# A change to a kernel

A Trainium2 kernel in Tile. Each change is traced through the code before it is run; then its result is given, and at the end why.

## The inputs

From the reference program:

~~~python
D_MODEL = 1024
BATCH = 1
SEQ = 256
DEPTH = 2
GRID_W = 64
CTX_LEN = 256
HEAD_DIM = 64
Q_BLOCK = 128
ROPE_THETA = 10000.0
EPS = 1e-6
N_EVEN = (DEPTH + 1) // 2
N_ODD = DEPTH // 2
A_WIDTH = D_MODEL // 2
A_GROUPS = A_WIDTH // HEAD_DIM
CHUNK = 128
B_HEADS = D_MODEL // (4 * HEAD_DIM)
B_WIDTH = B_HEADS * 2 * HEAD_DIM
E_SPLITS = (A_WIDTH, 2 * A_WIDTH, 2 * A_WIDTH + B_WIDTH, 2 * A_WIDTH + 2 * B_WIDTH)
E_IN = 2 * A_WIDTH + 3 * B_WIDTH
C_HEADS = (D_MODEL // 2) // HEAD_DIM
C_KV_HEADS = 2
C_GROUP = C_HEADS // C_KV_HEADS
C_WIDTH = C_HEADS * HEAD_DIM
C_KV_WIDTH = C_KV_HEADS * HEAD_DIM
D_WIDTH = D_MODEL // 2
D_BLOCKS = D_WIDTH // HEAD_DIM
CONV_W = 4
LRU_C = 8.0
O_SPLITS = (C_WIDTH, C_WIDTH + C_KV_WIDTH, C_WIDTH + 2 * C_KV_WIDTH, C_WIDTH + 2 * C_KV_WIDTH + D_WIDTH)
O_IN = C_WIDTH + 2 * C_KV_WIDTH + 2 * D_WIDTH
FFN_DIM = 2816
N_EXPERTS = 8
TOP_K = 2
kernel_name = 'hybrid_diffusion_gmlp_diffattn_gqa_rglru_moe'
~~~

The reference program's inputs, by name, type and shape:

~~~text
x: float32 [1, 256, 1024]
c: float32 [1, 1024]
ctx: float32 [1, 256, 1024]
c_ctx: float32 [1024]
w_mod: float32 [2, 1024, 6144]
b_mod: float32 [2, 6144]
norm_mix_g: float32 [2, 1024]
norm_ffn_g: float32 [2, 1024]
w_out: float32 [2, 1024, 1024]
e_w_in: float32 [1, 1024, 2560]
a_norm_g: float32 [1, 512]
a_ws: float32 [1, 8, 128, 128]
a_bs: float32 [1, 8, 128]
b_qnorm_g: float32 [1, 64]
b_knorm_g: float32 [1, 64]
b_lq1: float32 [1, 64]
b_lk1: float32 [1, 64]
b_lq2: float32 [1, 64]
b_lk2: float32 [1, 64]
b_subln_g: float32 [1, 128]
ffn_w1: float32 [1, 1024, 2816]
ffn_w3: float32 [1, 1024, 2816]
ffn_w2: float32 [1, 2816, 1024]
o_w_in: float32 [1, 1024, 1792]
c_qnorm_g: float32 [1, 64]
c_knorm_g: float32 [1, 64]
d_conv_w: float32 [1, 4, 512]
d_conv_b: float32 [1, 512]
d_wa: float32 [1, 2, 8, 64, 64]
d_ba: float32 [1, 2, 512]
d_wx: float32 [1, 2, 8, 64, 64]
d_bx: float32 [1, 2, 512]
d_lambda: float32 [1, 2, 512]
router_w: float32 [1, 1024, 8]
router_b: float32 [1, 8]
moe_w1: float32 [1, 8, 1024, 2816]
moe_w3: float32 [1, 8, 1024, 2816]
moe_w2: float32 [1, 8, 2816, 1024]
~~~

## The kernel

This version passes the check below. Parts that the changes do not touch are left out, as marked.

~~~python
import math
from collections import deque
from contextlib import ExitStack, nullcontext
import numpy as np
import concourse.bacc as bacc
import concourse.bass as bass
import concourse.tile as tile
from concourse import mybir
from concourse.bass_utils import run_bass_kernel_spmd
F32 = mybir.dt.float32
F32R = mybir.dt.float32r
I32 = mybir.dt.int32
# ... lines 13 to 15 left out
PSUM = bass.MemoryType.PSUM
SP = mybir.EngineType.SP
D = 1024
T = 256
FF = 2816
NE = 8
EPS = 1e-6
GRID_W = 64
LAM_INIT = 0.8 - 0.6 * math.exp(0.0)
C_ID, C_TRI, C_IOTA, C_IOTA2, C_COS, C_SIN, C_Z, C_Z1, C_LOW, C_E, C_CAP = 0, 128, 256, 384, 512, 640, 768, 832, 896, 960, 968
C_N = 976
GROUPS = (1, 5, 3, 3, 3, 2, 2, 2)
CAPS = tuple(32 * g for g in GROUPS)
BUNDLES = (
    (((0, 0),) * 4,),
    (tuple((1, g) for g in range(4)), ((1, 4), (2, 0), (2, 1), (2, 2))),
    (((5, 0), (5, 1), (6, 0), (6, 1)),),
# ... lines 33 to 41 stand in the diff
    c[:, C_ID:C_ID + 128] = np.eye(128)
    c[:, C_TRI:C_TRI + 128] = np.triu(np.ones((128, 128)), 1)
    c[:, C_IOTA:C_IOTA + 128] = np.arange(128)
    c[:, C_IOTA2:C_IOTA2 + 128] = np.arange(128) % 32
    half = 16
    freqs = np.float32(10000.0) ** (-np.arange(half, dtype=np.float32) / np.float32(half))
    t = np.arange(T)
    cos = np.zeros((T, 64), np.float32)
    sin = np.zeros((T, 64), np.float32)
    for a, pos in enumerate((t // GRID_W, t % GRID_W)):
# ... lines 52 to 69 left out
def layout(inputs):
    a = {n: np.ascontiguousarray(np.asarray(v)) for n, v in inputs.items()}
    wr = a["router_w"][0].reshape(8, 128, NE).transpose(1, 0, 2).reshape(128, 64)
    vec = np.concatenate([a[n].reshape(-1, 128).T for n, _ in SMALL] + [wr], axis=1)
# ... lines 74 to 77 left out
    gone = [n for n, _ in SMALL if n != "norm_ffn_g"] + ["router_w"]
    return {**{n: v for n, v in a.items() if n not in gone}, "vec": np.ascontiguousarray(vec), "brow": brow, "cst": shape_constants()}
FILL = dict(
    k0=((0, 6),), v0=((0, 8),), va0=((0, 7),), ua0=((0, 9), (0, 4), (0, 5)), out0=(),
# ... lines 82 to 85 left out
class Net:
    def __init__(self, tc, I, out):
        self.tc, self.nc, self.I, self.out = tc, tc.nc, I, out
# ... lines 89 to 91 left out
        self.ring = deque()
        self.eidx = None
        self.share = self.after = None
        self.tasks = []
        self.plan, self.pos = [], 0
    def spawn(self, gen, delay=0):
        task = [delay, gen]
        self.tasks.append(task)
        if delay <= 0:
            self.advance(task)
# ... lines 102 to 106 left out
    def pump(self, n=1):
        for _ in range(n):
# ... lines 109 to 112 left out
    def drain(self):
        while self.tasks:
            self.pump()
    def pool(self, name, bufs=1, **k):
        return self.tc.tile_pool(name=name, bufs=bufs, reuse_waits="tile", **k)
    def ps(self, name="ps"):
        return self.pp.tile([128, 512], F32, tag="ps", name=name)
    def row(self, name="row", dt=F32):
        return self.rp.tile([128, 512], dt, tag="row", name=name)
    def split(self, hi, lo, src):
        a = self.nc.scalar.activation(hi, src, AF.Copy)
        return a.ins, self.nc.vector.tensor_tensor(lo, src, hi, op=ALU.subtract).ins
    def extra_weights(self, pool, raw, split, last=None):
        if pool is None:
            self.ring = deque(x for x in self.ring if x[0] is self.wp)
            self.xw = None
        else:
            self.ring.extendleft([(pool, "raw", raw)] * raw)
            self.xw = (pool, raw, split)
        self.xend = 1 << 30 if last is None else 1 + max(i for i, w in enumerate(self.plan) if w["key"] == last)
    def wtile(self, kind, dt):
        if kind == "raw":
            pool, tag, bufs = self.ring[0]
            self.ring.rotate(-1)
            return pool.tile([128, 2048], dt, tag=tag, name="raw", bufs=bufs)
        more = 0 if self.xw is None else self.xw[2]
        i = self.cnt[kind] = self.cnt.get(kind, -1) + 1
        own = i % (2 + more) < 2
        return (self.wp if own else self.xw[0]).tile([128, 2048], dt, tag=kind, name=kind, bufs=2 if own else more)
    def plan_w(self, key, src, shape, split=True, late=False):
        parts = src if isinstance(src, list) else [(0, 128, src)]
        self.plan.append(dict(key=key, parts=parts, shape=shape, split=split, late=late, raw=None, hl=None))
    def ahead(self, raws=None, splits=None):
        more = self.xw or (None, 0, 0)
        raws = len(self.ring) if raws is None else raws
        splits = 1 + more[2] if splits is None else splits
        end = self.pos + raws if self.xw is None else min(self.pos + raws, self.xend)
        for w in self.plan[self.pos:end]:
            if w["late"] and self.eidx is None:
                break
            if w["raw"] is None:
                a, b = w["shape"]
                w["raw"] = self.wtile("raw", F32)[:, 0:a * b].rearrange("p (a b) -> p a b", a=a)
                for p0, p1, src in w["parts"]:
                    self.load = self.nc.sync.dma_start(w["raw"][p0:p1], src() if callable(src) else src)
            if w["split"] and splits > 0:
                splits -= 1
                if w["hl"] is None:
                    a, b = w["shape"]
                    hi, lo = (self.wtile(k, F32R)[:, 0:a * b].rearrange("p (a b) -> p a b", a=a) for k in ("whi", "wlo"))
                    nc, raw = self.nc, w["raw"]
                    nc.scalar.activation(hi, raw, AF.Copy)
                    n = 0 if self.share is None else int(self.share * b) // 32 * 32
                    nc.vector.tensor_tensor(lo[:, :, n:], raw[:, :, n:], hi[:, :, n:], op=ALU.subtract)
                    if n:
                        nc.gpsimd.tensor_tensor(lo[:, :, :n], raw[:, :, :n], hi[:, :, :n], op=ALU.subtract)
                    w["hl"] = (hi, lo)
    def W(self, key):
        w = self.plan[self.pos]
        assert w["key"] == key, (w["key"], key)
        self.ahead(None, 1 if w["split"] else 0)
        self.pos += 1
        self.last = w["raw"]
        return w["hl"] if w["split"] else w["raw"]
    def mm3(self, o, lh, ll, rh, rl, start, stop):
        mm = self.nc.tensor.matmul
        mm(o, lh, rh, start=start, stop=False)
        mm(o, lh, rl, start=False, stop=False)
        mm(o, ll, rh, start=False, stop=stop)
    def powm(self, out, ss, n):
        g = self.nc.gpsimd
        g.tensor_scalar(out, ss, 1.0 / n, EPS, op0=ALU.mult, op1=ALU.add)
        g.tensor_tensor(out, out, self.mhalf[:, 0:out.shape[-1]] if len(out.shape) == 2 else self.mhalf, op=ALU.pow)
    def setup(self):
        nc, I, es = self.nc, self.I, self.es
# ... lines 188 to 190 left out
        self.ring.extend([(self.wp, "raw", 3)] * 3)
        self.mp = es.enter_context(self.pool("small", bufs=2))
        self.dp = es.enter_context(self.pool("dram", space=bass.MemoryType.DRAM))
        self.pp = es.enter_context(self.pool("psum", bufs=8, space=PSUM))
        cp = self.cp
        vec = cp.tile([128, I["vec"].shape[1]], F32, name="vec")
        nc.sync.dma_start(vec, I["vec"])
        self.ahead(2, 0)
# ... lines 199 to 201 left out
        self.ident = cst[:, C_ID:C_ID + 128]
        X = self.xp.tile([128, 4, D], F32, name="X")
        self.X = X
        for b in range(4):
            nc.sync.dma_start(X[:, b], I["ctx" if b > 1 else "x"][0, (b % 2) * 128:(b % 2 + 1) * 128])
# ... lines 207 to 212 left out
        self.rows = ExitStack()
        self.rp = self.rows.enter_context(self.pool("rows", bufs=11, side="right"))
        self.hs = ExitStack()
# ... lines 216 to 271 left out
        nc, I, cp, cst = self.nc, self.I, self.cp, self.cst
# ... lines 273 to 304 left out
    def mod_chunk(self, l, ci, delay=1):
        nc, I = self.nc, self.I
        s, half = ci // 2, ci % 2
        ps = self.ps("pmod")
        for h in range(2):
            raw = self.W(("mod", l, ci, h))
            for k in range(4):
                nc.tensor.matmul(ps[k * 32:k * 32 + 32], self.cv[:, h * 4 + k], raw[:, k], start=h == 0, stop=h == 1,
                                 tile_position=(0, 32 * k))
# ... lines 314 to 343 left out
    def mod_vec(self, p, l, ci, delay):
        v = self.nc.vector
        s, half = ci // 2, ci % 2
        acc = [p.tile([128, 512], F32, tag="macc", name="macc", bufs=4) for _ in range(1 if l == 1 and s > 1 else 2)]
# ... lines 348 to 403 left out
    def rms(self, b, scratch):
        nc = self.nc
        ss = self.mp.tile([128, 2], F32, tag="ss", name="ss", bufs=8)
# ... lines 407 to 416 left out
    def norm_T(self, l, which, b, xn, k4):
        nc = self.nc
        ks = slice(k4 * 4, k4 * 4 + 4)
# ... lines 420 to 424 left out
        pt = self.ps("ptn")
# ... lines 426 to 438 left out
    def norm_block(self, l, which, b, ready=None):
# ... lines 440 to 446 left out
    def until(self, cond):
        while not cond():
            self.pump()
# ... lines 450 to 453 left out
    def rows_half(self, key, h, ps, blocks, n, w=None):
        nk = 2048 // n
        hi, lo = self.W((key, h)) if w is None else w
        for k in range(nk):
            kk = h * nk + k
            for i, b in enumerate(blocks):
                bs = slice(b * 128, (b + 1) * 128)
# ... lines 461 to 466 left out
        ps = [self.ps() for _ in blocks]
# ... lines 468 to 470 left out
    def rows_pairs(self, key, done):
        w = [self.W((key, 0)), self.W((key, 1))]
        for p in range(2):
            ps = [self.ps() for _ in range(2)]
            for kk in range(8):
                hi, lo = w[kk // 4]
                for i in range(2):
                    bs = slice((p * 2 + i) * 128, (p * 2 + i + 1) * 128)
# ... lines 479 to 484 left out
    def head_norm_rope(self, ps, nh, tabs, b, perm=False):
# ... lines 486 to 488 left out
        ss = self.mp.tile([128, 8], F32, tag="hss", name="hss", bufs=4)[:, 0:nh]
# ... lines 490 to 492 left out
        nc.vector.tensor_reduce(ss, v3(t1), axis=AX.X, op=ALU.add)
        self.powm(rs, ss, 64)
        if perm:
            src = ps.rearrange("p (n g d) -> p n g d", n=2, d=64)
            dst = qn.rearrange("p (g n d) -> p n g d", n=2, d=64)
# ... lines 498 to 517 left out
        nc.scalar.activation(out, ps, AF.Copy, scale=0.5)
# ... lines 519 to 524 left out
        self.nc.vector.tensor_tensor(lo, ps, hi, op=ALU.subtract)
# ... lines 526 to 530 left out
    def out_proj(self, l, y_tile, yT, blocks, halves, gates, done):
        nc = self.nc
        order = [h * 4 + k for h in halves for k in range(4)]
# ... lines 534 to 539 left out
        def mm(kk, b, ps, w):
            bs = slice(b * 128, (b + 1) * 128)
            self.mm3(ps, yT[0][:, kk, bs], yT[1][:, kk, bs], w[0][:, kk % 4], w[1][:, kk % 4], kk == order[0], kk == order[-1])
        y_tile(order[0])
        y_tile(order[1])
        ps = [self.ps() for _ in blocks]
# ... lines 546 to 575 left out
    def attend0(self, b, h, po, qT, kT, v, yb):
# ... lines 577 to 579 left out
        Ps, ss = [], []
        for c in range(2):
# ... lines 582 to 584 left out
            P = self.row("P")
# ... lines 586 to 594 left out
        pt = self.ps("pt")
        for kb in range(nk // 128):
            nc.tensor.transpose(pt[:, kb * 128:(kb + 1) * 128], Ps[0][:, kb * 128:(kb + 1) * 128], self.ident)
        PT = self.row("PT")
# ... lines 599 to 612 left out
        nc.vector.tensor_tensor(v3(yb), v3(po), r4.unsqueeze(2).broadcast_to([128, 4, 128]), op=ALU.mult)
        nc.gpsimd.tensor_tensor(v3(yb), v3(yb), self.sub.unsqueeze(1).broadcast_to([128, 4, 128]), op=ALU.mult)
    def startup(self, mp):
        nc = self.nc
        X4 = range(4)
        with self.pool("start") as p:
# ... lines 619 to 621 left out
            def turn(b, xn):
                for k4 in range(2):
# ... lines 624 to 626 left out
                    dst = xT[:, k4 * 4:k4 * 4 + 4, b * 128:(b + 1) * 128]
# ... lines 628 to 632 left out
            def modulate(k4):
                ks = slice(k4 * 4, k4 * 4 + 4)
# ... lines 635 to 638 left out
                for k in range(k4 * 4, k4 * 4 + 4):
# ... lines 640 to 643 left out
                    last = self.split(self.hT[0][:, k], self.hT[1][:, k], t)
# ... lines 645 to 658 left out
            last = modulate(0)
# ... lines 660 to 663 left out
            last = modulate(1)
# ... lines 665 to 669 left out
    def layer0_mixer(self):
        nc, I = self.nc, self.I
# ... lines 672 to 675 left out
        ps = self.startup(p)
        with self.pool("mix0b") as p:
# ... lines 678 to 683 left out
            ready = set()
# ... lines 685 to 705 left out
            def attention():
                while len(ready) < 8:
                    yield 1
                for b in X4:
                    po = self.ps("po")
# ... lines 711 to 714 left out
            gated = set()
            def va_block(b, ps):
# ... lines 717 to 719 left out
                ss = self.mp.tile([128, 1], F32, tag="ss", name="ss", bufs=8)
# ... lines 721 to 738 left out
            def gmlp():
                while len(gated) < 8:
                    yield 1
                for g2 in range(4):
                    pm = self.ps("pm")
                    for i in range(2):
                        g = g2 * 2 + i
                        gs = slice(g * 64, (g + 1) * 64)
                        o = pm[:, i * 256:(i + 1) * 256].rearrange("p (b d) -> p b d", b=4)
                        nc.tensor.matmul(o, wsT[:, g], vg[:, :, gs], start=True, stop=True)
                        bs = self.col[:, self.o_a_bs + g:self.o_a_bs + g + 1]
# ... lines 750 to 769 left out
    def plan_ffn(self):
        I = self.I
        last = FF // 256 - 1
# ... lines 773 to 783 left out
    def ffn0(self):
        nc = self.nc
        with self.pool("ffn") as p, self.pool("ffnw") as wx:
            Y = p.tile([128, 4, D], F32, name="Y")
            self.extra_weights(wx, 2, 0, ("ffn_w2", FF // 256 - 1))
            last = FF // 256 - 1
            def hidden(c):
# ... lines 791 to 794 left out
                po = {(f, m): self.ps("ph") for f in range(2) for m in range(2)} if c == 0 else {}
# ... lines 796 to 818 left out
            def down(cs, gs):
                ws = [self.W(("ffn_w2", c)) for c in cs]
                steps = [(g, w, f) for g, w in zip(gs, ws) for f in range(2)]
                for b2 in range(2):
                    py = {(b, n): self.ps("py") for b in (0, 1) for n in (0, 1)}
                    for i, ((gh, gl), w, f) in enumerate(steps):
                        for b in range(2):
                            bs = slice((b2 * 2 + b) * 128, (b2 * 2 + b + 1) * 128)
# ... lines 827 to 861 left out
        for m, dst in enumerate((rs, ivs)):
# ... lines 863 to 905 left out
    def attend1(self, b, g, po, S, qT, kT, v, yr):
        nc = self.nc
        Ps = []
        for n in range(2):
# ... lines 910 to 912 left out
            P = self.row("P")
# ... lines 914 to 917 left out
        for n in range(2):
            pt = self.ps("pt")
            for kb in range(4):
                nc.tensor.transpose(pt[:, kb * 128:(kb + 1) * 128], Ps[n][:, kb * 128:(kb + 1) * 128], self.ident)
            PT = self.row("PT")
# ... lines 923 to 945 left out
    def layer1_mixer(self, p, yr):
        nc, I = self.nc, self.I
# ... lines 948 to 952 left out
        ready = self.ready
        with ExitStack() as es:
# ... lines 955 to 967 left out
            As = (xd, self.X[:, 2:4].rearrange("p b (h n) -> p (b h) n", n=512))
            self.until(lambda: {0, 1} <= ready)
            def q_block(b, ps):
# ... lines 971 to 973 left out
                for g in range(4):
                    nc.tensor.transpose(pt[:, g * 128:(g + 1) * 128], o[:, g * 128:(g + 1) * 128], self.ident)
                nc.scalar.activation(qT[:, :, b * 128:(b + 1) * 128], pt.rearrange("p (g t) -> p g t", g=4), AF.Copy)
                ready.add(("q", b))
            def q_proj():
                ps = self.rows_proj("q", range(2), 512)
                for b in range(2):
                    self.spawn(q_block(b, ps[b]), 2 * b)
            def kv_block(b, ps):
                nc.scalar.activation(v[:, b], ps[:, 128:256], AF.Copy)
# ... lines 984 to 986 left out
                nc.tensor.transpose(pt[:, 0:128], o, self.ident)
                nc.vector.tensor_copy(kT[:, b * 128:(b + 1) * 128], pt[:, 0:128])
                ready.add(("k", b))
            def kv_proj():
                hi, lo = self.W(("kv", 0))
                for pair in range(2):
                    self.until(lambda: {2 * pair, 2 * pair + 1} <= ready)
                    ps = [self.ps() for _ in range(2)]
                    for k in range(8):
                        for i in range(2):
                            bs = slice((pair * 2 + i) * 128, (pair * 2 + i + 1) * 128)
                            self.mm3(ps[i][:, 0:256], self.hT[0][:, k, bs], self.hT[1][:, k, bs], hi[:, k], lo[:, k], k == 0, k == 7)
                        if k % 2 == 1:
                            self.pump()
                        if k == 3 and pair == 0:
                            self.ahead()
                    for i in range(2):
                        self.spawn(kv_block(pair * 2 + i, ps[i]), 2 * i)
            def attention():
                while not all((n, b) in ready for n in "qk" for b in range(2 if n == "q" else 4)):
                    yield 1
                for b in range(2):
                    po = self.ps("po")
                    S = self.mp.tile([128, 8], F32, tag="ssum8", name="ssum8", bufs=2)
                    for g in range(4):
                        self.spawn(self.attend1(b, g, po, S, qT, kT, v, yr))
# ... lines 1013 to 1020 left out
            def xr_proj():
                for c in range(2):
                    hi, lo = self.W(("xr", c))
                    for f in range(2):
# ... lines 1025 to 1027 left out
                        for k in range(8):
# ... lines 1029 to 1031 left out
                            if k == 3 and f == 0:
                                self.ahead()
                        conv(t, ps)
                        self.spawn(self.lru_tile(t, bd, xd, rs, ivs, As), 5)
                        if t == 2:
                            self.spawn(attention())
            def gate_tile(t, ps):
                yield from self.gelu(gate[:, t], ps)
                ready.add(("gate", t))
            def gate_proj():
                for c in range(2):
                    hi, lo = self.W(("g", c))
                    for f in range(2):
                        cs = slice(f * 128, (f + 1) * 128)
                        ps = self.ps()
                        for k in range(8):
# ... lines 1048 to 1050 left out
                            if k == 3 and f == 0:
                                self.ahead()
                        self.spawn(gate_tile(c * 2 + f, ps[:, 0:256]))
# ... lines 1054 to 1056 left out
            self.spawn(self.lru(R, rs, ivs, As, gate, yr))
            xr_proj()
            gate_proj()
            self.hs.close()
            self.drain()
    def moe_consts(self, p):
        nc, v = self.nc, self.nc.vector
        AB = p.tile([128, 2, 8], F32, name="AB")
        self.BA = p.tile([128, 2, D], F32, tag="xt", name="BA", bufs=1)
        for i in range(2):
            self.mod_wide(None, 1, 3 + i, out=self.BA[:, i], col=AB[:, i])
        for half in range(2):
            gr = self.row("gr")
# ... lines 1070 to 1079 left out
        v.tensor_reduce(sb, wb.rearrange("p k e -> p e k"), axis=AX.X, op=ALU.add)
# ... lines 1081 to 1083 left out
        self.ss = p.tile([128, 2, 2], F32, name="ssr")
# ... lines 1085 to 1088 left out
    def ranks(self, t, out, x, n):
        v = self.nc.vector
        m = x.shape[1]
# ... lines 1092 to 1096 left out
        v.tensor_tensor(eq, a, b, op=ALU.is_equal)
        v.tensor_tensor(eq, eq, low.unsqueeze(1).broadcast_to([128, m, n, n]), op=ALU.mult)
        v.tensor_tensor(gt, gt, eq, op=ALU.add)
        v.tensor_reduce(out, gt, axis=AX.X, op=ALU.add)
    def moe_norm(self, b, c):
        nc, v = self.nc, self.nc.vector
        cs = slice(c * 512, (c + 1) * 512)
        x, hr = self.X[:, b], self.X[:, 2 + b]
        B2, A2 = self.BA[:, 0], self.BA[:, 1]
        nc.scalar.activation(self.row("sq"), x[:, cs], AF.Square, accum_out=self.ss[:, b, c:c + 1])
        if c:
            rs = self.mp.tile([128, 1], F32, tag="rs", name="rs", bufs=8)
            nc.gpsimd.tensor_tensor(rs, self.ss[:, b, 0:1], self.ss[:, b, 1:2], op=ALU.add)
            self.powm(rs, rs, D)
        yield 1 if c else 3 + b
        pt = self.ps("pth")
        for k in range(4):
            nc.tensor.transpose(pt[:, k * 128:(k + 1) * 128], x[:, (c * 4 + k) * 128:(c * 4 + k + 1) * 128], self.ident)
        xT = self.row("xT")
        nc.scalar.activation(xT, pt, AF.Copy)
        (v if c else nc.gpsimd).tensor_tensor(hr[:, cs], x[:, cs], A2[:, cs], op=ALU.mult)
# ... lines 1118 to 1123 left out
            v.tensor_tensor(self.lb, pb[:, 0:8], self.rb, op=ALU.add)
        pl = self.pl[b][:, 0:8]
        for k in range(4):
            nc.tensor.matmul(pl, xT[:, k * 128:(k + 1) * 128], self.wrA[:, c * 4 + k], start=c + k == 0, stop=c * 4 + k == 7)
        if c:
            v.scalar_tensor_tensor(self.lg[:, b], pl, rs, self.lb, op0=ALU.mult, op1=ALU.add)
            rank = self.rt.tile([128, 1, 8], F32, name=f"rank{b}")
            self.ranks(self.rt, rank, self.lg[:, b:b + 1], 8)
            last = v.tensor_scalar(self.V[:, 4 + b], rank[:, 0], 1.5, None, op0=ALU.is_lt)
            with self.tc.issue_after(last.ins):
# ... lines 1134 to 1145 stand in the diff
        nc.tensor.matmul(pc[:, 16:24], self.ones, sel[:, 0], start=True, stop=False)
        nc.tensor.matmul(pc[:, 16:24], tri, sel[:, 1], start=False, stop=True)
        nc.tensor.matmul(pc[:, 0:8], self.ones, sel[:, 0], start=True, stop=False)
        nc.tensor.matmul(pc[:, 0:8], self.ones, sel[:, 1], start=False, stop=True)
        v.tensor_copy(V[:, 1:4], pc[:, 0:24].rearrange("p (a e) -> p a e", a=3))
        self.slot = p.tile([128, 2, 8], F32, name="slot")
        S = p.tile([128, 8, 8], F32, name="S")
        def slots(r, src):
            v.scalar_tensor_tensor(self.slot[:, :, r], src[:, 2:4, r], 1.0, src[:, 4:6, r], op0=ALU.add, op1=ALU.mult)
            v.tensor_scalar(self.slot[:, :, r], self.slot[:, :, r], -1.0, None, op0=ALU.add)
# ... lines 1156 to 1160 left out
        R = p.tile([128, 7, 7], F32, tag="eq8", name="R", bufs=1)
        v.tensor_tensor(R, rk.broadcast_to([128, 7, 7]), cst[:, C_E:C_E + 7].unsqueeze(2).broadcast_to([128, 7, 7]), op=ALU.is_equal)
        def order(n, dst, src):
            VR = self.row("VR")[:, 0:n * 49].rearrange("p (n a b) -> p n a b", n=n, a=7)
            v.tensor_tensor(VR, src[:, :, 1:8].unsqueeze(2).broadcast_to([128, n, 7, 7]), R.unsqueeze(1).broadcast_to([128, n, 7, 7]), op=ALU.mult)
            v.tensor_copy(dst[:, :, 0:1], src[:, :, 0:1])
            v.tensor_reduce(dst[:, :, 1:8], VR, axis=AX.X, op=ALU.add)
        order(6, S[:, 0:6], V)
# ... lines 1169 to 1174 left out
        v.tensor_reduce(over[:, 0:1], over, axis=AX.X, op=ALU.max)
        v.tensor_copy(ints[:, 16:17], over[:, 0:1])
        self.ints = ints
        slots(slice(1, 8), S)
        mx = t.tile([128, 2], F32, name="mx")
        b8 = lambda a: a.unsqueeze(2).broadcast_to([128, 2, 8])
        v.tensor_reduce(mx, lg, axis=AX.X, op=ALU.max)
        v.tensor_tensor(lg, lg, b8(mx), op=ALU.subtract)
        nc.scalar.activation(lg, lg, AF.Exp)
        v.tensor_tensor(lg, lg, sel, op=ALU.mult)
        v.tensor_reduce(mx, lg, axis=AX.X, op=ALU.add)
        v.reciprocal(mx, mx)
# ... lines 1187 to 1199 stand in the diff
        with self.tc.issue_after(self.after) if self.after is not None else nullcontext():
# ... lines 1201 to 1248 stand in the diff
            return w[:, rows, cols].rearrange("o (k p) f -> p (o k) f", p=128)
        return src
    @staticmethod
    def moe_steps(order):
        return [(b, order[:i].count(b)) for i, b in enumerate(order)]
    @staticmethod
    def moe_phases(n):
        yield "up", 0, 0
        yield "up", 0, 1
# ... lines 1258 to 1263 left out
    def experts_of(bundle):
        return sorted({r for quad in bundle for r, _ in quad})
    def plan_moe(self, tag, bundles, order):
        steps = self.moe_steps(order)
        for kind, t, m in self.moe_phases(len(steps)):
            bundle = bundles[steps[t][0]]
            c0, n = CHUNKS[steps[t][1]]
            for i in range(4 if kind == "up" else n // 256):
                for r in self.experts_of(bundle):
                    if kind == "up":
                        src = self.moe_src(("moe_w1", "moe_w3")[m], r, slice(i * 256, (i + 1) * 256), slice(c0, c0 + n))
                        self.plan_w((tag, kind, t, m, i, r), src, (2, n), False, r > 0)
# ... lines 1276 to 1295 stand in the diff
            m = min(n // 2, 512)
            return [slice(c, c + m) for c in range(0, n, m)]
        def places(quad, n):
            return n // 8 if is_alone(quad) else 128
        def product(bundle, quad, out, lhs, w, cs, first, last):
            n = cs.stop - cs.start
            if len(self.experts_of(bundle)) == 1:
                mm(out[:, 0:n], lhs, w[quad[0][0]][:, cs], start=first, stop=last)
                return
            for s, (r, _) in enumerate(quad):
                ss = slice(s * 32, s * 32 + 32)
                mm(out[ss, 0:n], lhs[:, ss], w[r][:, cs], start=first, stop=last, tile_position=(0, s * 32))
        def product_alone(out, lhs, w, n, first, last):
            for s in range(n // 256):
                mm(out[s * 32:s * 32 + 32, 0:256], lhs, w[:, s * 256:(s + 1) * 256], start=first, stop=last, tile_position=(0, s * 32))
        def up(t, m):
            b, c = steps[t]
            n = CHUNKS[c][1]
            bundle = bundles[b]
            ph = [[self.ps("ph") for _ in parts(quad, n)] for quad in bundle]
            for i in range(4):
                w = {r: self.W((tag, "up", t, m, i, r)) for r in self.experts_of(bundle)}
                for k in range(2):
                    kk = i * 2 + k
                    wk = {r: x[:, k] for r, x in w.items()}
                    for q, quad in enumerate(bundle):
                        lhs = ready[b][q][0][:, kk]
                        if is_alone(quad):
                            product_alone(ph[q][0], lhs, wk[quad[0][0]], n, kk == 0, kk == 7)
                        else:
                            for h, cs in enumerate(parts(quad, n)):
                                product(bundle, quad, ph[q][h], lhs, wk, cs, kk == 0, kk == 7)
                        self.pump()
                self.ahead()
            if m == 0:
                st[t] = [[p.tile([128, 512], F32, tag="silu", name="silu", bufs=4) for _ in x] for x in ph]
            for q, quad in enumerate(bundle):
                for h, cs in enumerate(parts(quad, n)):
                    ps, wd = slice(0, places(quad, n)), cs.stop - cs.start
                    s, o = st[t][q][h][ps, 0:wd], ph[q][h][ps, 0:wd]
# ... lines 1336 to 1339 left out
        def turn(t):
            b, c = steps[t]
            n = CHUNKS[c][1]
            hid = []
            for q, quad in enumerate(bundles[b]):
                g = p.tile([128, 8, 128], F32, tag="gt", name="gt", bufs=2)
                m = places(quad, n)
                for h, cs in enumerate(parts(quad, n)):
                    pt = self.ps("ptg")
                    nf = (cs.stop - cs.start) // 128
                    for f in range(nf):
                        nc.tensor.transpose(pt[:, f * m:(f + 1) * m], st[t][q][h][0:m, f * 128:(f + 1) * 128], self.ident[0:m, 0:m])
                    dst = g[:, h * nf:(h + 1) * nf, 0:m]
                    src = pt[:, 0:nf * m].rearrange("p (f t) -> p f t", f=nf)
                    if h:
                        v.tensor_copy(dst, src)
                    else:
                        nc.scalar.activation(dst, src, AF.Copy)
                    yield 1
                hid.append(g)
            st[t] = hid
        def gated(b, q, y, cs, ps=slice(0, 128)):
            gs = ready[b][q][2]
            return v.scalar_tensor_tensor(y[0], y[1], gs[ps], self.G2[ps, cs], op0=ALU.mult, op1=ALU.mult)
        def scatter(b, ys, h):
            for b2 in range(2):
                po = self.ps("po")
                for q, y in enumerate(ys):
                    PT = ready[b][q][1][:, b2]
                    for i, x in enumerate(y):
                        one = PT if x.dtype == F32R else PT.bitcast(F32)
                        mm(po, one, x, start=q + i == 0, stop=q + 1 == len(ys) and i + 1 == len(y))
# ... lines 1372 to 1393 stand in the diff
                ys = []
                for q in range(len(bundle)):
                    y = acc[b][q][:, cs]
                    gated(b, q, (y, y), cs)
                    hi, lo = self.row("yh", F32R), self.row("yl", F32R)
                    self.split(hi, lo, y)
                    ys.append((hi, lo))
                yield 2
                yield from scatter(b, ys, h)
        def down(t, final):
            b, c = steps[t]
            n = CHUNKS[c][1]
            bundle = bundles[b]
            py = [[self.ps("py") for _ in parts(quad, D)] for quad in bundle]
            ni = n // 256
            for i in range(ni):
                w = {r: self.W((tag, "down", t, 0, i, r)) for r in self.experts_of(bundle)}
                for hs in ((0,), (1,)) if i == ni - 1 else ((0, 1),):
                    for f in range(2):
# ... lines 1413 to 1415 left out
                        for q, quad in enumerate(bundle):
                            g = st[t][q]
                            if is_alone(quad):
                                if 0 in hs:
                                    s = ff // 2 * 32
                                    product_alone(py[q][0], g[:, ff % 2, s:s + 32], wf[quad[0][0]], D, a, z)
                            else:
                                for h in hs:
                                    product(bundle, quad, py[q][h], g[:, ff], wf, parts(quad, D)[h], a, z)
                            self.pump()
                self.ahead()
            if final:
# ... lines 1428 to 1434 stand in the diff
                    y, o = acc[b][q][:, cs], py[q][h][:, 0:cs.stop - cs.start]
                    if c == 0:
                        nc.scalar.activation(y, o, AF.Copy)
# ... lines 1438 to 1443 stand in the diff
                for q in range(len(py)):
                    y = p.tile([128, 512], F32, tag="silu", name="yend", bufs=4)
# ... lines 1446 to 1514 stand in the diff
                cs = slice(m * 512, (m + 1) * 512)
                self.nc.sync.dma_start(self.out[0, b * 128:(b + 1) * 128, cs], self.X[:, b, cs])
    def build(self):
        nc, I = self.nc, self.I
        w = I["e_w_in"][0]
        self.plan_mod((0, 0))
        self.plan_rows("q0", w[:, 1024:1536], 512)
        q1 = self.plan.pop()
        self.plan_mod((0, 2), (0, 1), (0, 3))
        self.plan.append(q1)
        for nm, c0 in (("k0", 1536), ("v0", 2048), ("va0", 512), ("ua0", 0)):
# ... lines 1526 to 1532 left out
        self.plan_moe(0, BUNDLES, ORDER)
        self.setup()
        self.ready0, self.ready = set(), set()
# ... lines 1536 to 1539 left out
        with self.pool("yr", bufs=4) as yp:
            yr = [yp.tile([128, 512], F32, tag="row", name="yr") for _ in range(4)]
# ... lines 1542 to 1544 left out
            with self.pool("moea") as p, self.pool("ga1") as gp, self.pool("moew") as wx:
                self.pa = p
                self.rows.close()
                self.rp = self.rows.enter_context(self.pool("rows1", bufs=7, side="right"))
                with self.pool("yT1", side="right") as yp1:
                    yT = [yp1.tile([128, 8, 256], F32R, name="y1" + s) for s in "hl"]
                    self.extra_weights(wx, EXTRA, 0)
# ... lines 1552 to 1554 left out
                    def y_tile(t):
                        if t < 4:
                            pt = self.ps()[:, 0:256]
                            for b in range(2):
                                nc.tensor.transpose(pt[:, b * 128:(b + 1) * 128], yr[b][:, t * 128:(t + 1) * 128], self.ident)
# ... lines 1560 to 1562 left out
                    self.out_proj(1, y_tile, yT, range(2), (1, 0), G, lambda b, c: self.spawn(self.moe_norm(b, c)))
                    self.drain()
                self.rows.close()
# ... lines 1566 to 1570 left out
def kernel(**inputs):
    arrs = layout(inputs)
    nc = bacc.Bacc("TRN2", target_bir_lowering=False, num_devices=1)
    I = {n: nc.dram_tensor(f"in_{n}_dram", a.shape, mybir.dt.from_np(a.dtype), kind="ExternalInput").ap() for n, a in arrs.items()}
    out = nc.dram_tensor("out_0_dram", (1, T, D), F32, kind="ExternalOutput").ap()
# ... lines 1576 to 1579 left out
~~~

## The check

Each version is built for the chip and then run in the instruction-level simulator with its race detector on. The run must end, and the outputs must be finite and agree with the reference within bounds. A version can fail by a data race, a semaphore race, a deadlock, NaN or inf, wrong values, a read of memory that it has not written, or a refusal by the build. The simulator fills memory that was never written with NaN and refuses most reads of bytes that still belong to an earlier tile. Tile gives a tile its slot at its first write; tiles of one tag take their slots in the order in which the code first writes them, while other ready work may be reordered; a deadlock over slots is found when the kernel is built. The race detector takes semaphore waits and drains, with what follows from them, as order. Queue order serves between TensorE's matmuls and transposes, except in the row-tile case below; on another engine it does not order a compute instruction's write after an earlier compute instruction's read, whatever the distance. It also counts as data races, when nothing orders them, two engines on one PSUM bank and 32-partition quadrant, reads included; two matmuls from different row tiles of one tiling mode into one bank and quadrant; and two Pool instructions in which different Q7 cores both read or both write the same 16 partitions, the cores being counted from each operand's start partition. A wait on an engine's compute instruction covers its earlier compute instructions. Most reads of SBUF or PSUM bytes last written under another tensor's name are refused, padding included.

## Change 1, to the kernel above

~~~diff
--- before.py
+++ after.py
@@ -33,9 +33,10 @@
     (((3, 0), (3, 1), (3, 2), (4, 0)), ((4, 1), (4, 2), (7, 0), (7, 1))),
 )
 LEFT = (7, 3, 5, 3, 1, 2, 1, 1)
-EXTRA = 6
+EXTRA = 4
 CHUNKS = ((0, 1024), (1024, 1024), (2048, 768))
-ORDER = (0, 0, 1, 2, 0, 1, 2, 1, 2, 3, 3, 3)
+ORDER = (0, 3, 1, 0, 3, 1, 2, 2, 1, 3, 2, 0)
+GATHERS = ((3,), (1, 2))
 LRU_GROUPS = ((0, 1), (2, 3))
 def shape_constants():
     c = np.zeros((128, C_N), np.float32)
@@ -1134,12 +1135,16 @@
                 for h in range(2):
                     hs = slice(h * 512, (h + 1) * 512)
                     v.scalar_tensor_tensor(hr[:, hs], hr[:, hs], rs, B2[:, hs], op0=ALU.mult, op1=ALU.add)
+            if b == 0:
+                self.hd = self.dp.tile([T, D], F32, name="dramh")
+            nc.scalar.dma_start(self.hd[b * 128:(b + 1) * 128], hr)
     def route(self, p, t, first):
         nc, v = self.nc, self.nc.vector
         cst = self.cst
         lg, V = self.lg, self.V
         gate = t.tile([128, 2, 8], F32, name="gate")
         sel = V[:, 4:6]
+        self.gate_s = None
         tri = cst[:, C_TRI:C_TRI + 128]
         pc = self.ps()
         nc.tensor.matmul(pc[:, 8:16], tri, sel[:, 0], start=True, stop=True)
@@ -1187,13 +1192,14 @@
         v.tensor_tensor(gate, lg, b8(mx), op=ALU.mult)
         order(2, S[:, 6:8], gate)
         self.gate_s = S[:, 6:8]
-    def dispatch(self, p, quad, X, out):
+    def dispatch(self, p, quads, Xs, outs, done=None):
         nc, v = self.nc, self.nc.vector
-        alone = quad[0] == quad[1]
-        P = p.tile([128, 2, 128], F32R, tag="P1h", name="P1h", bufs=2)
+        alone = quads[0][0] == quads[0][1]
+        width = 128 * len(quads)
+        P = [self.row("P", F32R)[:, 0:width] for _ in range(2)]
         runs = []
-        for s, (r, g) in enumerate(quad):
-            if runs and runs[-1][0] == r:
+        for s, (r, g) in enumerate(x for quad in quads for x in quad):
+            if runs and runs[-1][0] == r and (alone or runs[-1][1] + runs[-1][3] == 32 * g) and 32 * s % 128:
                 runs[-1][3] += 32
             else:
                 runs.append([r, 32 * g, 32 * s, 32])
@@ -1201,48 +1207,50 @@
             for r, base, c, n in runs:
                 iota = self.cst[:, (C_IOTA2 if alone else C_IOTA):][:, 0:n]
                 for b in range(2):
-                    v.tensor_scalar(P[:, b, c:c + n], iota, float(base), self.slot[:, b, r:r + 1], op0=ALU.add, op1=ALU.is_equal)
+                    v.tensor_scalar(P[b][:, c:c + n], iota, float(base), self.slot[:, b, r:r + 1], op0=ALU.add, op1=ALU.is_equal)
         yield 1
-        rows = []
-        for m in range(2):
+        n = 32 if alone else width
+        each = min(8, 512 // n)
+        for k0 in range(0, 8, each):
             pg = self.ps("pg")
-            for i, (src, b) in enumerate(((self.hh, 0), (self.hl, 0), (self.hh, 1), (self.hl, 1))):
-                nc.tensor.matmul(pg, P[:, b], src[:, b, m * 512:(m + 1) * 512], start=i == 0, stop=i == 3)
-            g = self.row("g")
-            if m:
-                v.tensor_copy(g, pg)
+            for k in range(each):
+                o = pg[:, k * n:(k + 1) * n]
+                ks = slice((k0 + k) * 128, (k0 + k + 1) * 128)
+                for i, (src, b) in enumerate(((self.hh, 0), (self.hl, 0), (self.hh, 1), (self.hl, 1))):
+                    nc.tensor.matmul(o, src[:, b, ks], P[b][:, 0:n], start=i == 0, stop=i == 3)
+            m = n // len(quads)
+            for q, X in enumerate(Xs):
+                dst = X[:, k0:k0 + each]
+                src = pg[:, 0:each * n].rearrange("p (k t) -> p k t", k=each)[:, :, q * m:(q + 1) * m]
+                if (k0 // each + q) % 2:
+                    v.tensor_copy(dst, src)
+                else:
+                    nc.scalar.activation(dst, src, AF.Copy)
+            yield 1
+        if done is not None:
+            done()
+        while self.gate_s is None:
+            yield 1
+        for q, (quad, X, out) in enumerate(zip(quads, Xs, outs)):
+            pt = self.ps("ptd")
+            qs = slice(q * 128, (q + 1) * 128)
+            for b in range(2):
+                nc.tensor.transpose(pt[:, b * 128:(b + 1) * 128], P[b][:, qs].bitcast(F32), self.ident)
+            for b in range(2):
+                nc.tensor.matmul(pt[:, 256:264], P[b][:, qs].bitcast(F32), self.gate_s[:, b], start=b == 0, stop=b == 1)
+            PT = p.tile([128, 2, 128], F32R, tag="PT1h", name="PT1h", bufs=6)
+            gs = p.tile([128, 1], F32, tag="gs", name="gs", bufs=6)
+            v.tensor_copy(PT, pt[:, 0:256].rearrange("p (b t) -> p b t", b=2))
+            if len({r for r, _ in quad}) == 1:
+                after = v.tensor_copy(gs, pt[:, 256 + quad[0][0]:257 + quad[0][0]])
             else:
-                nc.scalar.activation(g, pg, AF.Copy)
-            rows.append(g)
-        yield 1
-        for m in range(2):
-            pg = self.ps("pgt")
-            for k in range(4):
-                nc.tensor.transpose(pg[:, k * 128:(k + 1) * 128], rows[m][:, k * 128:(k + 1) * 128], self.ident)
-            dst = X[:, m * 4:m * 4 + 4]
-            src = pg.rearrange("p (k t) -> p k t", k=4)[:, :, 0:dst.shape[2]]
-            if m:
-                v.tensor_copy(dst, src)
-            else:
-                nc.scalar.activation(dst, src, AF.Copy)
-        yield 1
-        pt = self.ps("ptd")
-        for b in range(2):
-            nc.tensor.transpose(pt[:, b * 128:(b + 1) * 128], P[:, b].bitcast(F32), self.ident)
-        for b in range(2):
-            nc.tensor.matmul(pt[:, 256:264], P[:, b].bitcast(F32), self.gate_s[:, b], start=b == 0, stop=b == 1)
-        PT = p.tile([128, 2, 128], F32R, tag="PT1h", name="PT1h", bufs=6)
-        gs = p.tile([128, 1], F32, tag="gs", name="gs", bufs=6)
-        v.tensor_copy(PT, pt[:, 0:256].rearrange("p (b t) -> p b t", b=2))
-        if len(runs) == 1:
-            after = v.tensor_copy(gs, pt[:, 256 + runs[0][0]:257 + runs[0][0]])
-        else:
-            for s, (r, _) in enumerate(quad):
-                ss = slice(s * 32, s * 32 + 32)
-                after = v.tensor_copy(gs[ss], pt[ss, 256 + r:257 + r])
-        if self.after is None:
-            self.after = after.ins
-        out.append((X, PT, gs))
+                for s, (r, _) in enumerate(quad):
+                    ss = slice(s * 32, s * 32 + 32)
+                    after = v.tensor_copy(gs[ss], pt[ss, 256 + r:257 + r])
+            if self.after is None:
+                self.after = after.ins
+            out.append((X, PT, gs))
+            yield 1
     def moe_src(self, nm, r, rows, cols):
         def src():
             w = self.I[nm][0, 0:1] if r == 0 else self.I[nm][0, bass.ds(self.eidx[r], 1)]
@@ -1276,20 +1284,13 @@
                     else:
                         src = self.moe_src("moe_w2", r, slice(c0 + i * 256, c0 + (i + 1) * 256), slice(0, D))
                         self.plan_w((tag, kind, t, m, i, r), src, (2, D), False, r > 0)
-    def experts(self, p, tag, bundles, order, started=None):
+    def experts(self, p, tag, bundles, order, ready):
         nc, v = self.nc, self.nc.vector
         mm = nc.tensor.matmul
         steps = self.moe_steps(order)
-        ready = {0: started} if started is not None else {}
-        acc, st = {}, {}
+        acc, st, turns = {}, {}, []
         def is_alone(quad):
             return quad[0] == quad[1]
-        def start(b):
-            ready[b] = []
-            n = len(bundles[b])
-            X = self.pa.tile([128, n, 8, 128], F32, tag="xt" if n > 1 else "xq", name="xt", bufs=1)
-            for q, quad in enumerate(bundles[b]):
-                self.spawn(self.dispatch(p, quad, X[:, q], ready[b]))
         def parts(quad, n):
             if is_alone(quad):
                 return [slice(0, 256)]
@@ -1372,22 +1373,30 @@
                 x = self.X[:, b2, h * 512:(h + 1) * 512]
                 v.tensor_tensor(x, x, po, op=ALU.add)
                 yield 1
+        def in_turn(gen):
+            while turns:
+                yield 1
+            turns.append(gen)
+            yield from gen
+            turns.clear()
+        def scatter_alone(PT, y):
+            for b2 in range(2):
+                for h in range(2):
+                    po = self.ps("po")
+                    for i in range(2):
+                        ss = slice((2 * h + i) * 32, (2 * h + i) * 32 + 32)
+                        mm(po[:, i * 256:(i + 1) * 256], PT[ss, b2].bitcast(F32), y[ss], start=True, stop=True, tile_position=(ss.start, 0))
+                    x = self.X[:, b2, h * 512:(h + 1) * 512]
+                    v.tensor_tensor(x, x, po, op=ALU.add)
+                yield 1
         def finish(b):
             bundle = bundles[b]
             for q, quad in enumerate(bundle):
                 if is_alone(quad):
-                    y, PT = acc[b][q], ready[b][q][1]
-                    for s in range(4):
-                        ss = slice(s * 32, s * 32 + 32)
-                        gated(b, q, (y[ss], y[ss]), slice(s * 256, s * 256 + 256), ss)
+                    y = acc[b][q]
+                    v.scalar_tensor_tensor(y, y, ready[b][q][2], self.G2q, op0=ALU.mult, op1=ALU.mult)
                     yield 2
-                    for b2 in range(2):
-                        for s in range(4):
-                            ss, cs = slice(s * 32, s * 32 + 32), slice(s * 256, s * 256 + 256)
-                            po = self.ps("po")[:, 0:256]
-                            mm(po, PT[ss, b2].bitcast(F32), y[ss], start=True, stop=True, tile_position=(s * 32, 0))
-                            v.tensor_tensor(self.X[:, b2, cs], self.X[:, b2, cs], po, op=ALU.add)
-                        yield 1
+                    yield from scatter_alone(ready[b][q][1], y)
                     return
             for h in range(2):
                 cs = slice(h * 512, h * 512 + 512)
@@ -1428,7 +1437,7 @@
                 return py
             if c == 0:
                 acc[b] = [p.tile([128, 256], F32, tag="yq", name="yacc", bufs=1) if is_alone(quad) else
-                          self.X[:, 2 + q] if b == 1 else p.tile([128, D], F32, tag="yacc", name="yacc", bufs=2)
+                          self.X[:, 2 + q] if b == 1 else p.tile([128, D], F32, tag="yacc", name="yacc", bufs=3)
                           for q, quad in enumerate(bundle)]
             for q, quad in enumerate(bundle):
                 for h, cs in enumerate(parts(quad, D)):
@@ -1438,6 +1447,11 @@
                     else:
                         v.tensor_tensor(y, y, o, op=ALU.add)
         def end(b, py):
+            if is_alone(bundles[b][0]):
+                y = p.tile([128, 256], F32, tag="yq", name="yend", bufs=1)
+                v.scalar_tensor_tensor(y, py[0][0][:, 0:256], ready[b][0][2], self.G2q, op0=ALU.mult, op1=ALU.mult)
+                yield from scatter_alone(ready[b][0][1], y)
+                return
             for h in range(2):
                 cs = slice(h * 512, h * 512 + 512)
                 ys = []
@@ -1446,69 +1460,91 @@
                     gated(b, q, (y, py[q][h]), cs)
                     ys.append((y,))
                 yield from scatter(b, ys, h)
-        def begin(i):
-            if i < len(steps) and steps[i][1] == 0 and steps[i][0] not in ready:
-                start(steps[i][0])
-        begin(0)
         n = len(steps)
         for kind, t, m in self.moe_phases(n):
             b, c = steps[t]
             if kind == "up":
                 if m == 0:
-                    if c == 0:
-                        self.until(lambda: len(ready[b]) == len(bundles[b]))
-                    begin(t + 1)
+                    self.until(lambda: len(ready[b]) == len(bundles[b]))
                 up(t, m)
                 if m == 1:
                     self.spawn(turn(t), 1)
             else:
                 self.until(lambda: not isinstance(st[t][0], list))
                 if t == n - 1:
-                    self.spawn(finish(b))
+                    self.spawn(in_turn(finish(b)))
                 py = down(t, t == n - 1)
                 if t == n - 1:
                     self.drain()
                     for _ in end(b, py):
                         pass
                 elif c == len(CHUNKS) - 1 and t < n - 1:
-                    self.spawn(finish(b))
+                    self.spawn(in_turn(finish(b)))
         self.drain()
     def moe(self, gp):
         nc = self.nc
         self.ring.extendleft([(self.wp, kind, 2) for kind in ("whi", "wlo") for _ in range(2)])
         self.ahead()
         with self.pool("moeb") as p:
-            self.hh = p.tile([128, 2, D], F32R, name="hh")
-            self.hl = p.tile([128, 2, D], F32R, name="hl")
-            for b in range(2):
-                nc.scalar.activation(self.hh[:, b], self.X[:, 2 + b], AF.Copy)
-                for h in range(2):
-                    hs = slice(h * 512, (h + 1) * 512)
-                    last = (nc.vector if b else nc.gpsimd).tensor_tensor(self.hl[:, b, hs], self.X[:, 2 + b, hs], self.hh[:, b, hs].bitcast(F32), op=ALU.subtract)
-            zero = []
+            self.split_rows(p)
+            ready = {b: [] for b in range(len(BUNDLES))}
             def gate2():
                 yield 16
                 self.G2, = self.mod_wide(gp, 1, 5)
+                self.G2q = self.pa.tile([128, 256], F32, name="G2q")
+                for i in range(4):
+                    ss = slice(i * 32, i * 32 + 32)
+                    nc.gpsimd.tensor_copy(self.G2q[ss], self.G2[ss, i * 256:(i + 1) * 256])
             def first():
                 X = self.pa.tile([128, 8, 32], F32, tag="xa", name="xa")
-                self.spawn(self.dispatch(p, BUNDLES[0][0], X, zero))
+                self.spawn(self.dispatch(p, BUNDLES[0], [X], [ready[0]]))
+            def gathered():
+                self.ring.extendleft([(p, "hl", 1), (p, "hh", 1)])
             with self.pool("route") as t:
                 self.route(self.pa, t, first)
+            self.ahead()
+            tiles = {}
+            for i, bs in enumerate(GATHERS):
+                for b in bs:
+                    n = len(BUNDLES[b])
+                    X = self.pa.tile([128, n, 8, 128], F32, tag="xq" if n == 1 else f"xt{i or ''}", name="xt", bufs=1)
+                    tiles[b] = [X[:, q] for q in range(n)]
+            def gathers():
+                for i, bs in enumerate(GATHERS):
+                    quads, Xs, outs = ([f(b, q) for b in bs for q in range(len(BUNDLES[b]))] for f in
+                                       (lambda b, q: BUNDLES[b][q], lambda b, q: tiles[b][q], lambda b, q: ready[b]))
+                    yield from self.dispatch(p, quads, Xs, outs, gathered if i == len(GATHERS) - 1 else None)
+            self.spawn(gathers())
             self.spawn(gate2())
-            self.ahead()
-            self.experts(p, 0, BUNDLES, ORDER, zero)
+            self.experts(p, 0, BUNDLES, ORDER, ready)
             self.store()
             any_over = nc.values_load(self.ints[0:1, 16:17], min_val=0, max_val=1)
             with self.tc.If(any_over > 0):
+                self.ring = deque(x for x in self.ring if x[0] is not p)
+                for b in range(2):
+                    nc.sync.dma_start(self.X[:, 2 + b], self.hd[b * 128:(b + 1) * 128])
+                self.split_rows(p)
                 for r in range(NE):
                     over = nc.values_load(self.ints[0:1, 8 + r:9 + r], min_val=0, max_val=1)
                     with self.tc.If(over > 0):
-                        bundles = (tuple(tuple((r, g + j) for j in range(4)) for g in range(GROUPS[r], GROUPS[r] + LEFT[r], 4)),)
+                        quads = tuple(tuple((r, g + j) for j in range(4)) for g in range(GROUPS[r], GROUPS[r] + LEFT[r], 4))
                         self.after = None
-                        self.plan_moe(1 + r, bundles, (0,) * 3)
-                        self.experts(p, 1 + r, bundles, (0,) * 3)
+                        ready = {0: []}
+                        X = self.pa.tile([128, len(quads), 8, 128], F32, tag="xt", name="xt", bufs=1)
+                        self.spawn(self.dispatch(p, quads, [X[:, q] for q in range(len(quads))], [ready[0] for _ in quads]))
+                        self.plan_moe(1 + r, (quads,), (0,) * 3)
+                        self.experts(p, 1 + r, (quads,), (0,) * 3, ready)
                 self.store()
             self.extra_weights(None, 0, 0)
+    def split_rows(self, p):
+        nc = self.nc
+        self.hh = p.tile([128, 2, D], F32R, tag="hh", name="hh", bufs=1)
+        self.hl = p.tile([128, 2, D], F32R, tag="hl", name="hl", bufs=1)
+        for b in range(2):
+            nc.scalar.activation(self.hh[:, b], self.X[:, 2 + b], AF.Copy)
+            for h in range(2):
+                hs = slice(h * 512, (h + 1) * 512)
+                (nc.vector if b else nc.gpsimd).tensor_tensor(self.hl[:, b, hs], self.X[:, 2 + b, hs], self.hh[:, b, hs].bitcast(F32), op=ALU.subtract)
     def store(self):
         for m in range(2):
             for b in range(2):
~~~

### Trace

**Step 1. The hunks.**
1. Constants: `EXTRA` 6→4, new `ORDER` ending in bundle 0, `GATHERS = ((3,), (1, 2))`.
2. `moe_norm`: `hr` is stored to the new DRAM tile `dramh` from the ScalarE queue.
3. `route`: `self.gate_s = None` at the start.
4. `dispatch`: takes several quads. `P` becomes two "row" tiles. The gather is a direct matmul into `pg` column groups. Per-quad `ptd`, `PT1h`, `gs` follow.
5. `experts`: takes `ready`; `start` and `begin` are removed; `turns` is added.
6. `in_turn`, `scatter_alone`: two row-tiled matmuls per `po`; `finish` uses `G2q`.
7. Tag "yacc": bufs 2→3.
8. `end`: an alone branch with a "yq" tile `yend`.
9. `moe`: `split_rows`, `G2q`, tags "xt"/"xt1", `gathered` puts tags hh/hl in the weight ring, and the `If` block reloads `X[:, 2:4]`.

**Step 2. The order.** `moe_steps` gives (0,0), (3,0), (1,0), (0,1), (3,1), (1,1), (2,0), (2,1), (1,2), (3,2), (2,2), (0,2). Each bundle appears three times, matching `len(CHUNKS)` = 3. The last step, t = 11, is bundle 0. Its one quad is `((0,0),)*4`, so `is_alone` holds. At t = 11 `finish(0)` is spawned and drained, then `end(0, py)` runs. Both reach `scatter_alone`.

**Step 3. Runs in `dispatch`.**
- Alone: s=0 opens [0,0,0,32]; s=1..3 extend it (`alone`, 32·s % 128 ≠ 0) to n=128, against `C_IOTA2` (128 wide).
- Gather 0, bundle 3, width 256: r3 [0,0,96], r4 [0,96,32]. At s=4, 128 % 128 = 0 opens r4 [32,128,64]. Then r7 [0,192,64]. Columns 0..255 are all written.
- Gather 1, bundles 1 and 2, width 384: r1 [0,0,128], r1 [128,128,32], r2 [0,160,96], r5 [0,256,64], r6 [0,320,64]. Total 384 ≤ 512, and no run exceeds the 128-wide iota.

Every column read from `P[b]` has a writer.

**Step 4. The gather matmuls.**
- Alone: n=32, `each`=8, 256 columns.
- Width 256: `each`=2, 512 columns, k0 = 0, 2, 4, 6.
- Width 384: `each`=1, k0 = 0..7.

Do several groups in one bank clear each other's bits? Each k runs `start=i == 0` to `stop=i == 3` before the next k begins. The Trainium skill, "PSUM — Partial Sum Buffer", says a start clears bits, not data, so the finished columns survive. These matmuls use the full 128 rows, so queue order serves.

The evacuation alternates `v.tensor_copy` and `nc.scalar.activation` by `(k0 // each + q) % 2`. With two quads both engines read the same `pg` bank. Tile serialises same-bank pairs of two engines within one tile, which closes that pair. `m` = 128, and `dst` [128, each, 128] matches `src`; alone gives 32 on both sides.

**Step 5. Slot counts.**
- "PT1h" and "gs": 1 + 2 + 3 = 6 quads against bufs 6.
- "yacc": bundle 3 takes 2 at t=1, bundle 2 takes 1 at t=6, and bundle 3 finishes only after t=9. Bundle 1 uses `X[:, 2+q]`. Peak 3 = bufs 3.
- "yq" (bufs 1): `yend` takes the slot of `acc[0][0]`, whose last readers are in `finish(0)`, drained before `end`.
- X tiles: bundle 3 "xt", bundle 1 "xt1", bundle 2 "xq", one each. "xt" follows `BA`, whose last readers are in `moe_norm`.

No count exceeds its slots.

**Step 6. hh/hl in the ring.** `gathered` fires after the last gather matmul of gather 1 has been traced. hh is [128, 2, 1024] × 4 B = 8 KiB, and a raw tile [128, 2048] × 4 B is 8 KiB. The raw tile waits for the release of hh, whose readers were traced earlier. Inside the `If`, ring entries of `p` are dropped before `split_rows` takes the tags again. Which pool serves as the row pool in this phase lies in lines left out. The SBUF total cannot be formed from the printed lines.

**Step 7. `dramh`.** Written for b = 0 and 1 after the final `scalar_tensor_tensor` on `hr`. It is read only in the `If`. Is `self.hd` defined when b = 1 runs? That depends on the spawn order in `out_proj`, which is left out. The pool tile is tracked, and the later write of `X[:, 2+q]` as `acc[1]` waits on the DMA's read.

**Step 8. `G2q`.** Four Pool copies, i = 0..3: write `G2q[32i:32i+32]`, read `G2[32i:32i+32, 256i:256i+256]`. Source and destination start on the same partition. Cores are counted from each operand's start, but copy i and copy j touch different partitions, so no 16-partition group is shared between two of the copies. All 128 × 256 elements are written before t = 11. Partition group s holds gate columns s·256.., which is the layout `product_alone` gives `acc`. The `scalar_tensor_tensor` has all inputs starting at partition 0, and in `end` only `py[0][0]` comes from PSUM, which is legal.

**Step 9. `scatter_alone`.** Before the change each s took its own tile: `po = self.ps("po")[:, 0:256]` stood inside the s loop. Now `po = self.ps("po")` stands in the h loop, above `for i in range(2)`. For b2 = 0:
- h=0, i=0: `ss` = 0:32, `tile_position=(0, 0)`, writes `po[:, 0:256]`.
- h=0, i=1: `ss` = 32:64, `tile_position=(32, 0)`, writes `po[:, 256:512]`.
- h=1: row tiles 64 and 96, columns 0:256 and 256:512 of the next `po`.

`po` is [128, 512] fp32, 2 KiB per partition, exactly one bank. The stationary `PT[ss, b2]` is 32 × 128, so each matmul writes all four quadrants. Both matmuls have K = 32 and the same tiling mode, with different row tiles.

Does anything order them? They are adjacent on TensorE, with no drain or wait between the two `mm` lines. The only consumer, `v.tensor_tensor(x, x, po)`, comes after both. The columns are disjoint, so there is no data dependency. Tile gives two TensorE instructions queue order only, which does not serve across row tiles. The Trainium skill, "PSUM — Partial Sum Buffer", states that different row tiles cannot access one bank at the same time, that software must synchronise them, and that such writes raised error 1004. The check lists this pair as a data race. The code is on the main path: `finish(0)` at t = 11, first pair b2 = 0, h = 0.

**Step 10. Remaining places.** `in_turn` keeps the `finish` generators sequential at trace time. `finish(1)`, `finish(3)` and `finish(2)` at t = 8, 9, 10 each clear `turns` on exit, so no trace-time loop is left open. `while self.gate_s is None` ends once `route` returns and `until` pumps. The values of `scatter_alone` are arithmetically right: column (2h+i)·256 takes partition group 2h+i.

**Step 11. Weighing.** Steps 3 to 8 and 10 close on printed lines; SBUF space and the row pool depth could not be summed and remain a lesser risk at build time. The row-tile pair in Step 9 occurs on every schedule, eight times across `finish(0)` and `end(0)`, and no line orders it. The forecast is a data race: two matmuls from row tiles 0 and 32 into one `po` bank in `scatter_alone`.

Verdict before the run: it fails with a data race (chance of passing: 5 in 100).

### Result

The version failed with a data race.

~~~text
PsumBankConflict: PSUM bank conflict (core 0): PE WRITE(po_10946) and the earlier PE WRITE(po_10946) both use PSUM bank 0, partitions 0-31, and nothing orders them: the earlier instruction is PE instruction #6799 and engine PE is only synchronized with PE instructions through #6790. PSUM collision: two Tensor Engine matmuls from different row tiles (stationary operands at SBUF partitions 0 and 32, tiling mode 32x128) write the same PSUM bank quadrant (partitions 0-127 and 0-127) without ordering. The PE array runs different row tiles of one tiling mode concurrently; on trn2 this is NRT error 1004 (PSUM_COLLISION) at 4 or more fp32 columns per matmul and silently wrong sums at 1-2 columns.
Prior Instruction I-10947 :  PE Matmult out=[dt.float32@po_10946_set:[[512, 128], [1, 256]]] in=[dt.float32@yacc_7110_set:[[256, 32], [1, 256]], dt.float32@PT1h_6621_set:[[256, 32], [1, 128]]] start_tensor_calc=True stop_tensor_calc=True tile_size=(32, 128) tile_position=(0, 0) 
Current Instruction I-10948 :  PE Matmult out=[dt.float32@po_10946_set+256:[[512, 128], [1, 256]]] in=[dt.float32@yacc_7110_set+8192:[[256, 32], [1, 256]], dt.float32@PT1h_6621_set+8192:[[256, 32], [1, 128]]] start_tensor_calc=True stop_tensor_calc=True tile_size=(32, 128) tile_position=(32, 0)  update:S[PE_49]+=10
~~~

## Trying a fix

Step 9 found it: #6799 is the earlier `mm`, row tile 0, I-10948 the later, row tile 32, both in `po_10946`; PE is synchronized only through #6790. Each bank needs one row tile: pair both `b2` halves of one `s`, which keeps the wide add.

~~~diff
--- before.py
+++ after.py
@@ -1381,13 +1381,13 @@
             turns.clear()
         def scatter_alone(PT, y):
-            for b2 in range(2):
-                for h in range(2):
-                    po = self.ps("po")
-                    for i in range(2):
-                        ss = slice((2 * h + i) * 32, (2 * h + i) * 32 + 32)
-                        mm(po[:, i * 256:(i + 1) * 256], PT[ss, b2].bitcast(F32), y[ss], start=True, stop=True, tile_position=(ss.start, 0))
-                    x = self.X[:, b2, h * 512:(h + 1) * 512]
-                    v.tensor_tensor(x, x, po, op=ALU.add)
-                yield 1
+            for s in range(4):
+                ss = slice(s * 32, s * 32 + 32)
+                po = self.ps("po")
+                for b2 in range(2):
+                    mm(po[:, b2 * 256:(b2 + 1) * 256], PT[ss, b2].bitcast(F32), y[ss], start=True, stop=True, tile_position=(s * 32, 0))
+                x = self.X[:, 0:2, s * 256:(s + 1) * 256]
+                v.tensor_tensor(x, x, po.rearrange("p (b d) -> p b d", b=2), op=ALU.add)
+                if s % 2:
+                    yield 1
         def finish(b):
             bundle = bundles[b]
~~~

Both matmuls into a `po` now use row tile `s`, where queue order serves; the second start clears bits, not data. Reusing a bank for another row tile waits for the add that read it. Each call still takes four PSUM tiles and four adds, and no SBUF. The add becomes [128, 2, 256] on both sides. The remaining risk is a fault in `end(0)`, the final stores or the `If` block that the stop hid. Chance of passing: 85 in 100.

The patched version passed the check.

The run confirms that one row tile per `po` closes the reported conflict, and no second fault showed; the patched version was not run on a chip. The patch cures the fault and keeps four tiles and four wide adds per call. It gives up only the pairing by adjacent columns: each add now waits for both `b2` products. The other hunks passed together, so none is proven alone, and no printed line shows whether the run entered the `If` block.

## Why change 1 failed

The Trainium skill, "PSUM — Partial Sum Buffer", decides the case: different row tiles may not access one bank at the same time, and software must order them, because queue order does not. Before the change, each s had its own `po` tile, hence its own bank. A chip would be harmed: at 256 fp32 columns per matmul, overlapping writes give error 1004 (not run on a chip).

The trace in hindsight. Step 9 decided it and named the pair that the message reports. The count of eight pairs in Step 11 holds: 2 × 2 per call, two calls. One sentence of Step 11 is false: it counts Step 7 among the steps that close on printed lines, although Step 7 left the definition of `self.hd` for b = 1 open on the left-out lines of `out_proj`.

The doubts over SBUF space, the row pool depth (Step 6) and `self.hd` being defined for b = 1 (Step 7) rested on left-out lines. The build succeeded and the patched version differs only in `scatter_alone`, so all three are settled for the check. Step 8 closed the `G2q` Pool copies on disjoint partitions, and the patched version passed with them.

To carry over. When a change packs several matmul outputs into one PSUM tile, compare their `tile_position` rows: matmuls from different row tiles of one tiling mode that write one bank and quadrant need separate PSUM tiles, or a synchronization between them, even at disjoint columns. Queue order serves between writes from the same row tile, so these may share a tile.
